# A change to a kernel

A Trainium2 kernel in raw Bass. Each change is traced through the code before it is run; then its result is given, and at the end why.

## The inputs

From the reference program:

~~~python
D_MODEL = 1024
BATCH = 1
SEQ = 512
DEPTH = 2
MIX_WIDTH = D_MODEL
CONV_A_WIDTH = MIX_WIDTH // 4
DIFF_WIDTH = MIX_WIDTH // 2
CONF_WIDTH = MIX_WIDTH - CONV_A_WIDTH - DIFF_WIDTH
N_DIFF_HEADS = 4
DIFF_HEAD_DIM = DIFF_WIDTH // (2 * N_DIFF_HEADS)
DIFF_V_DIM = 2 * DIFF_HEAD_DIM
SHORT_CONV_K = 3
CONF_CONV_K = 31
ROPE_THETA = 10000.0
Q_BLOCK = 128
FFN_HIDDEN = -(-8 * D_MODEL // (3 * 256)) * 256
RMS_EPS = 1e-6
LN_EPS = 1e-5
IN_SPLITS = [CONV_A_WIDTH, CONV_A_WIDTH, CONV_A_WIDTH,
             DIFF_WIDTH, DIFF_WIDTH, DIFF_WIDTH,
             2 * CONF_WIDTH]
IN_WIDTH = sum(IN_SPLITS)
DEPTH_2 = 1
CHUNK = 64
EPS = 1e-6
A_HEADS = 8
A_DK = 128
A_DV = 128
A_QK = A_HEADS * A_DK
A_VW = A_HEADS * A_DV
CONV_K = 4
A_CONV_CH = 2 * A_QK + A_VW
B_HEADS = 16
B_DH = 64
B_W = B_HEADS * B_DH
BAND_CHUNKS = 8
BAND_LEN = (BAND_CHUNKS + 1) * CHUNK
MAX_REL = 256
N_REL = (CHUNK - 1) + MAX_REL + 1
MEM_LEN = 256
M_HEADS = 4
M_DH = D_MODEL // M_HEADS
def setup_inputs(seed=0):
    out = dict(first_inputs(seed))
    for name, value in second_inputs(seed + 1).items():
        if name != "x":
            out[name + "_2"] = value
    return out
def setup_inputs(seed=0):
    import zlib
    import numpy as np
    out = dict(_drawn_inputs(seed))
    spreads = {}
    factors = {'glu_b': 4.56,
     'conf_ln_g': 4.948,
     'conf_ln_b': 4.841,
     'diff_subln_g': 3.403,
     'ffn_norm_g': 2.713,
     'norm_mix_2': 4.711,
     'head_norm_2': 8.0,
     'norm_xattn_2': 8.0,
     'norm_mem_2': 8.0,
     'norm_ffn_2': 15.004,
     'norm_final_2': 7.963}
    for name, (base, spread) in spreads.items():
        noise = np.random.default_rng([zlib.crc32(name.encode()), seed]).standard_normal(out[name].shape)
        drawn = base * np.exp(spread * noise) if base else spread * noise
        out[name] = __import__('jax').numpy.asarray(drawn.astype(out[name].dtype))
    for name, factor in factors.items():
        out[name] = (out[name] * factor).astype(out[name].dtype)
    return out
~~~

## The kernel

This version passes the check below. Parts that the changes do not touch are left out, as marked.

~~~python
import math
from contextlib import ExitStack
import numpy as np
import concourse.bass as bass
from concourse import mybir
F32 = mybir.dt.float32
F32R = mybir.dt.float32r
I32 = mybir.dt.int32
ALU = mybir.AluOpType
ACT = mybir.ActivationFunctionType
AX = mybir.AxisListType.X
P = 128
S = 512
# ... lines 14 to 17 left out
HALF = FC // 2
# ... lines 19 to 74 left out
def memory(nc, ctx):
# ... lines 76 to 86 left out
    def run(off, limit, *named):
        out = []
        for name, shape in named:
            t, off = at(name, shape, off, F32, limit)
            out.append(t)
        return out
    m.X = sb("X", [P, DC, S])
    m.HH = sb("HH", [P, DC, S], F32R)
    m.HL = sb("HL", [P, DC, S], F32R)
    m.WR = [sb(f"WR{i}", [P, 2048]) for i in range(2)]
    m.WH = [sb(f"WH{i}", [P, 2048], F32R) for i in range(2)]
    m.WL = [sb(f"WL{i}", [P, 2048], F32R) for i in range(2)]
    con_off = cur[0]
    m.CON = sb("CON", [P, NCON])
    lam_off = (cur[0] + VEC["lam0"] * 4 + 31) // 32 * 32
    m.VECS = sb("VECS", [P, NVEC + 8])
    m.RSTD = sb("RSTD", [P, S])
    m.RCOL = sb("RCOL", [P, 4])
    m.STAT = [sb(f"STAT{i}", [P, S]) for i in range(2)]
    m.SQ = [sb(f"SQ{i}", [P, S]) for i in range(2)]
    m.SMALL = sb("SMALL", [P, 256])
    m.NEWT = sb("NEWT", [P, 4])
    g0 = cur[0]
    b0 = end // 64 * 64 - 2 * HALF * S * 4
    m.BH, b1 = at("BH", [P, HALF, S], b0, F32R)
    m.BL, _ = at("BL", [P, HALF, S], b1, F32R)
    m.PB = [ctx.enter_context(nc.psum_tensor(f"PB{i}", [P, S], F32)) for i in range(8)]
    tail0, tail1 = b0 + 8 * S * 4, b1 + 8 * S * 4
    m.POSI, _ = at("POSI", [P, S], b0 + 10 * S * 4, I32)
    m.POSF, m.ANG, m.KF = run(tail1, end, ("POSF", [P, S]), ("ANG", [P, S]), ("KF", [P, S]))
    qr2, qr3 = at("qr2", [P, S], b0 + 10 * S * 4)[0], at("qr3", [P, S], b1 + 10 * S * 4)[0]
    m.COS, m.SIN = run(g0, b0, ("COS", [P, S]), ("SIN", [P, S]))
    g1 = g0 + 4096
    names = [("qr0", [P, S]), ("qr1", [P, S]), ("Q", [P, 4, S]), ("K", [P, 4, S]), ("VT", [P, 4, S]), ("cx", [P, 2 + S]),
             ("cp0", [P, 30 + S]), ("cp1", [P, 30 + S]), ("cc0", [P, S]), ("cc1", [P, S]), ("ct", [P, S]), ("sm", [P, 96]), ("rcos", [P, S])]
    names += [(f"pa{i}{n}", [P, S]) for i in range(3) for n in range(2)]
    m.qr0, m.qr1, m.Q, m.K, m.VT, m.cx, cp0, cp1, cc0, cc1, m.ct, m.sm, rcos, *pa = run(g1, b0, *names)
    pa += run(tail1, end, ("pa30", [P, S]), ("pa31", [P, S]))
    m.RCOS, m.RSIN, m.R2 = rcos, m.ct, rcos
    m.qr, m.cp, m.cc, m.cacc = (m.qr0, m.qr1, qr2, qr3), (cp0, cp1), (cc0, cc1), m.qr0
    m.pa = [pa[2 * i:2 * i + 2] for i in range(4)]
# ... lines 128 to 134 stand in the diff
    for g in range(2):
        dn += [(f"UT{g}", [P, 2, S]), (f"WT{g}", [P, 2, S]), (f"PT{g}", [P, 2, S]), (f"QD{g}", [P, 2, S]),
               (f"KD{g}", [P, 2, S]), (f"EL{g}", [P, 2, 8])]
    dn += [("ZZ1", [P, S]), ("ZZ", [P, S]), ("TT", [P, S]), ("YY", [P, S])]
    for i in range(2):
        dn += [(f"UM{i}", [P, S]), (f"bk{i}", [P, S]), (f"bv{i}", [P, S])]
    dn += [("z0", [P, S]), ("z1", [P, S]), ("DT", [P, S])]
    off, spot = d0, {}
    for name, shape in dn:
        spot[name] = off
        off += (int(np.prod(shape[1:])) * 4 + 31) // 32 * 32
    assert off <= end, off - end
    t = {name: at(name, shape, spot[name])[0] for name, shape in dn if not name.endswith("place")}
    m.O, m.RC, m.l2c, m.zc = (t[n] for n in ("O", "RC", "l2c", "zc"))
    causal = con_off + 4 * C_CAUS
    m.UU, m.SS = ([t[n], at(n + "1", [P, 2, P], causal + 1024 * i, F32, con_off + 4 * C_INCL)[0]] for i, n in enumerate(("UU", "SS")))
    m.UT, m.WT, m.PT, m.QD, m.KD, m.EL = ([t[f"{n}{g}"] for g in range(2)] for n in ("UT", "WT", "PT", "QD", "KD", "EL"))
    m.DT = t["DT"]
    m.ZZ = [t["ZZ"], t["ZZ1"]]
    m.TT = [t["TT"], at("TT1", [P, S], spot["Rplace"])[0]]
    m.YY = [t["YY"], at("YY1", [P, S], con_off + 4 * C_RST)[0]]
    m.UM, m.bk, m.bv, m.zs = ([t[f"{n}{i}"] for i in range(2)] for n in ("UM", "bk", "bv", "z"))
# ... lines 157 to 165 stand in the diff
    m.OH, _ = at("OH", [P, DC, S], spot["UT0"], F32R, spot["KD0"])
    mem_off = b0 - 8 * 256 * 4 - 1056
    m.MT, m.mr, m.mc = run(mem_off, b0, ("MT", [P, 8, 256]), ("mr", [P, 256]), ("mc", [P, 4]))
    m.ML, _ = at("ML", [P, 8, 256], mem_off, F32R)
    s0 = g0 + 16384
    names = []
    for i in range(2):
        names += [(f"QB{i}", [P, S]), (f"KB{i}", [P, S]), (f"VB{i}", [P, 4, 256])]
    names += [(f"b{n}{i}{j}", [P, S]) for i in range(2) for j in range(2) for n in "tp"]
    names += [("bsm", [P, 32])]
    t = dict(zip([n for n, _ in names], run(s0, mem_off, *names)))
    m.QB, m.KB, m.VB = ([t[f"{n}B{i}"] for i in range(2)] for n in "QKV")
    m.bt, m.bp = ([[t[f"b{n}{i}{j}"] for j in range(2)] for i in range(2)] for n in "tp")
    m.bsm = t["bsm"]
    bo0, = run(tail0, b1, ("bo0", [P, S]))
    bo1, = run(tail1, end, ("bo1", [P, S]))
    m.bo = (bo0, bo1)
    m.R1, = run(s0, mem_off, ("R1", [P, S]))
    m.SGB = m.X
    m.MH, kk0 = at("MH", [P, 8, 256], g0 + 8192, F32R)
    m.QX, = run(g0, g0 + 8192, ("QX", [P, 4, S]))
    names = [("KK", [P, 8, 256]), ("VV", [P, 2, D]), ("xsm", [P, 64])]
    for i in range(2):
        names += [(f"xp{i}", [P, 2, 256]), (f"xpt{i}", [P, 2, S])]
    t = dict(zip([n for n, _ in names], run(kk0, mem_off, *names)))
    m.KK, m.VV, m.xsm = t["KK"], t["VV"], t["xsm"]
    m.xp, m.xpt = ([t[f"{n}{i}"] for i in range(2)] for n in ("xp", "xpt"))
    xo0, = run(tail0, b1, ("xo0", [P, 2, S]))
    xo1, = run(tail1, end, ("xo1", [P, 2, S]))
    m.xo = (xo0, xo1)
    return m
KINDS = {
    "wload": (), "consts": (), "split": ("A:whi", "G:wlo"), "splitd": ("A:whi", "A:wneg"), "mm": (), "memload": (), "bias": ("G:bias",),
    "gain": ("A:hh", "V:hl"), "sq0": ("A:sq0",), "sq": ("A:sq", "V:acc"), "res": ("V:res",),
# ... lines 200 to 207 left out
    "score": (), "smax": ("V:smax0", "V:smax1"), "sexp": ("A:sexp",), "snorm": ("V:snorm",),
    "strans": ("A:strans",), "spv": ("A:spv",), "hnorm": ("V:hnorm",),
    "ffn": ("V:ff1", "A:ff2", "V:ff3", "V:ff"),
    "gg": ("V:gg",),
    "padz": ("V:padz",), "rs2": ("V:rcol", "V:c1"),
    "gates1": ("V:ab", "A:beta"), "soft1": ("V:dtb", "A:edt", "A:alog"), "soft2": ("V:udt", "A:ldt"), "soft3": (),
    "gates3": ("V:dcum", "V:rg", "V:rlast", "A:reg", "A:rdec"),
    "gates4": ("A:rct",), "gates5": ("A:rhi", "V:rlo"),
    "nt": ("V:nt",), "dq1": ("V:dq1",), "dq2": ("V:dq2",), "dq3": ("A:dq3",),
    "p1": ("A:p1q",), "p2": ("A:pks",), "peq": ("V:peq",), "prow": (), "p4": ("V:p4a", "V:p4", "A:pdec"), "p4n": ("V:pkn",), "p4d": ("V:pdn",),
    "p5": (), "p6": ("V:psq",), "p6v": ("A:pbv",),
    "p8": (), "p9": ("V:pbk", "A:pkd"), "p11": (), "p12": ("V:pum",), "p13": (),
    "p14": ("V:ppt",), "p15": ("V:pqd", "V:pel"),
    "i1": ("V:iz0", "V:iz"), "i2": ("A:it",), "i3": ("V:iy",), "i4": (),
    "i6z": ("V:izn",), "i7u": (), "i7w": (), "i8u": ("A:iut",), "i8w": ("A:iwt",),
    "c1": ("V:c1u",), "c2": (), "c3a": (), "c3": ("A:c3",), "c4": ("V:c4",),
    "za": ("V:za1",), "zact": ("A:za",), "zg": ("V:zg1", "V:zg"), "ga": ("V:ga1",), "gact": ("A:ga",), "ya": ("V:ya",),
    "bqin": ("V:bq",), "bkin": ("V:bkk",), "bvin": ("A:bv",), "bsc": ("V:bmax",), "bscore": (), "bexp": ("A:bexp",),
    "bnorm": ("V:bnorm",), "btrans": ("A:btrans",), "bpv": ("A:bpv",),
    "gb": ("V:gb1",), "gbact": ("A:gb",), "ysum": ("V:ys1", "V:ysum"), "yop": ("A:hh", "V:hl"),
    "mssq0": ("A:mssq0",), "mssq": ("A:mssq", "V:macc"), "mop": ("A:bh", "V:blv"),
    "mkin": ("V:mk",), "mvin": ("A:mv",), "mqin": ("V:mq",), "xscore": (), "xmax": ("V:xmax",), "xexp": ("A:xexp",), "xnorm": ("V:xnorm",),
    "xtrans": (), "xcopy": ("A:xc0", "A:xc1"), "xpv": ("A:xpv",),
    "finv": ("V:finv",), "out": (),
    "away": (), "back": (),
}
SHARED = {
    "rope_tab_v": "rt1 rt3 rt5", "rope_tab_a": "rt2 rt4", "lambda_v": "lam1 lam gg", "glu_v": "glu1 glu2 glu", "ln_v": "lnsub lnmul ssq2",
    "rotate_v": "rcos rsin rots rot", "short_v": "sh1 sh2 sh3 sh4a sh4", "smax_v": "smax0 smax1", "squares_a": "ssq ssqa ssqb",
    "ffn_v": "ff1 ff3 ff", "gates_v": "rcol c1 ab dtb udt dcum rg rlast rlo", "gates_a": "beta edt alog ldt reg rdec rct rhi",
    "conv_v": "dq1 dq2 padz", "prepare_a": "p1q pks pdec pbv pkd", "prepare_v": "peq pkn psq p4a p4 pdn pbk pum ppt pqd pel",
    "invert_v": "iz0 iz iy izn", "invert_a": "it iut iwt", "scan_v": "c1u c4", "zgate_v": "za1 zg1 zg",
    "band_in_v": "bq bkk", "ysum_v": "ys1 ysum", "xcopy_a": "xc0 xc1",
# ... lines 241 to 246 stand in the diff
    out = []
    for l in range(LAYERS):
        out += [(f"w_in{l}", i, 8, 256) for i in range(11)] + [(f"w_out{l}", i, 8, 256) for i in range(4)]
        for hf in range(2):
            out += [(f"w_gu{l}{hf}", i, 8, 256) for i in range(11)] + [(f"w_dn{l}{hf}", i, HALF, 128) for i in range(8)]
    out += [("ab2", 0, 8, 128)]
    qkv, za, ga = ([(n, i, 8, 256) for i in range(c)] for n, c in (("qkv2", 12), ("za2", 4), ("ga2", 4)))
    gb, mixed = iter([("gb2", i, 8, 256) for i in range(4)]), []
    for i, x in enumerate(qkv):
        mixed += [x] + [next(gb) for _ in range(GATES_AFTER.get(i + 1, 0))] + (za[0:1] if i == 8 else [])
    out += mixed + za[1:2] + ga[0:2] + za[2:3] + ga[2:4] + za[3:4]
    out += list(gb) + [("wa2", i, 8, 256) for i in range(4)]
    for i in range(8):
        out += [("qk2", i, 8, 256)]
        if i % 2 == 0:
            out += [("vb2", i // 2, 8, 256)]
    for n in ("wb2", "wo2"):
        out += [(n, i, 8, 256) for i in range(4)]
    out += [(n, i, 8, 256) for n, i in MEMORY_UNITS] + [("mo2", i, 8, 256) for i in range(4)]
    for hf in range(2):
        out += [(f"w_gu2{hf}", i, 8, 256) for i in range(11)] + [(f"w_dn2{hf}", i, HALF, 128) for i in range(8)]
    return out
def by_dma(unit):
    return unit[0] in ("w_in0", "w_in1") and unit[1] >= (4 if unit[0] == "w_in0" else 2)
ROUGH = {
    "score": [("T", 0.1, 0.43)], "smax": [("V", 0.3, 0.28)], "sexp": [("A", 0.7, 0.23)], "snorm": [("V", 0.5, 0.14)],
    "strans": [("T", 0.1, 0.11), ("A", 0.2, 0.12)], "spv": [("T", 0.1, 0.22), ("A", 0.3, 0)], "hnorm": [("V", 0.8, 0)],
    "ssq": [("A", 0.7, 0)], "ssq2": [("A", 1.3, 0), ("V", 0.8, 0)], "colsum": [("T", 0.9, 0)], "rsqrt": [("V", 2.3, 0)],
    "diag": [("V", 0.8, 0)], "spread": [("T", 0.9, 0)], "settle": [("A", 0.7, 0)], "opv": [("A", 0.7, 0), ("V", 0.7, 0)],
    "opg": [("A", 0.7, 0), ("G", 1.3, 0)], "tap": [("V", 0.8, 0)], "lnsum": [("T", 1.8, 0)], "lnsub": [("V", 1.5, 0)],
    "glu": [("V", 2.7, 0)], "lam": [("V", 0.9, 0)], "lnmul": [("V", 1.4, 0)], "lnact": [("A", 1.9, 0)], "scaled": [("V", 1.4, 0)], "r2": [("A", 0.6, 0)], "qkin": [("A", 0.6, 0)], "vin": [("A", 0.5, 0)],
    "rot": [("T", 0.9, 0), ("V", 1.5, 0)], "sh1": [("V", 0.9, 0)], "sh2": [("V", 0.8, 0)], "sh3": [("V", 2.2, 0)], "sh4": [("V", 1.5, 0)],
    "res": [("V", 0.7, 0)], "gain": [("A", 0.7, 0), ("V", 0.8, 0)], "sq0": [("A", 0.7, 0)], "sq": [("A", 0.7, 0), ("V", 0.8, 0)],
# ... lines 280 to 289 left out
    "ga": [("V", 0.7, 0)], "gact": [("A", 0.65, 0)], "gb": [("V", 0.7, 0)], "gbact": [("A", 0.65, 0)], "ya": [("V", 0.7, 0)], "bqin": [("V", 0.7, 0)], "bkin": [("V", 0.7, 0)], "bvin": [("A", 0.5, 0)],
# ... lines 291 to 297 left out
class Clock:
# ... lines 299 to 308 left out
    def run(self, engine, us, after):
        start = max(self.free[engine], after)
        self.free[engine] = start + us
        return self.free[engine]
class Room:
    def __init__(self, i):
        self.i, self.held, self.after, self.turn = i, False, [], 0
    def free(self, *after):
        self.after, self.held = list(after), False
# ... lines 318 to 335 left out
        self.b, self.after, self.n, self.time = room.i, after, None, 0.0
# ... lines 337 to 343 left out
class Order:
# ... lines 345 to 358 left out
    def pass_time(self, kind, key, given):
# ... lines 360 to 364 left out
        if kind == "mm":
# ... lines 366 to 368 left out
            t = ends["T"] = c.run("T", len(ks) * (1 if part else 2) * cols * 0.000445, t)
        if kind in ("split", "splitd"):
            t = c.known(self.unit_end[key[0] - 2].done) if key[0] >= 2 else 0.0
            ends["A"] = c.run("A", 2.0 if kind == "split" else 4.0, t)
            if kind == "split":
                ends["G"] = c.run("G", 6.3, ends["A"])
# ... lines 375 to 377 left out
        elif kind != "mm":
            n = key[-1] + 1 if kind in BY_BLOCK else 0
            for engine, fixed, each in ROUGH.get(kind, ()):
                t = ends[engine] = c.run(engine, fixed + each * n, t)
# ... lines 382 to 406 left out
        clock.lane, clock.weaving, before = it[0], it[1] > 0, clock.steps
# ... lines 408 to 429 left out
def order(m):
# ... lines 431 to 471 left out
    def opening(name, op, ks, early):
# ... lines 473 to 478 left out
        for n, (u, j) in enumerate(jobs):
# ... lines 480 to 483 left out
            for part in range(2):
                yield from span(u, j, part, 0, early, True, op=op, tile=tiles[n][1], mode="F", n=S, ks=ks)
        for (u, j), (room, t) in zip(jobs, tiles):
            for part in range(2):
                yield from span(u, j, part, early, len(ks), True, op=op, tile=t, mode="F", n=S, ks=ks)
# ... lines 489 to 494 left out
    def unit(name, op, mode="F", n=S, blocks=4, ks=None, fine=False, ring=None):
# ... lines 496 to 532 left out
    class Follow:
        def __init__(self, site, sums, gain=None):
            self.site, self.sums, self.gain = site, sums, gain
            self.op, self.toks = Operand(m.HH, m.HL, 8), [None] * len(sums)
# ... lines 537 to 542 left out
        def squares(self, c, x):
            for i, (acc, after, scale) in enumerate(self.sums):
                scale = scale(c) if scale else 1.0
                if c == 0:
                    step("sq0", self.site, i, acc=acc, x=x, after=after, scale=scale)
                    self.toks[i] = at("sq0", self.site, i)
                else:
                    q = sqring.take()
                    step("sq", self.site, i, c, acc=acc, x=x, q=q.i, after=q.after, scale=scale, prev=self.toks[i])
                    self.toks[i] = at("acc", self.site, i, c)
                    q.free(self.toks[i])
    def gained(site, op, c, gain, x):
        step("gain", site, c, gain=gain(c), x=x, after=hfree[0])
        op.hi[c], op.lo[c] = at("hh", site, c), at("hl", site, c)
# ... lines 557 to 560 left out
    def rsqrt(key, t, j0, n, col, scale, eps, after=(), sums=None, extra=None):
        step("rsqrt", *key, tile=t, j0=j0, n=n, col=col, scale=scale, eps=eps, after=after, sums=sums, extra=extra)
        return at("rsqrt", *key)
    def spread(key, room, col, nb, tok, after=()):
# ... lines 565 to 571 left out
    def settle(key, room, t, dst, nb, after=()):
# ... lines 573 to 596 left out
    def rnorm(key, srcs, toks, col, scale, eps, nb=4, after=(), sums=None, extra=None):
# ... lines 598 to 613 left out
        rc = rsqrt(key, t, 0, nb, col, scale, eps, after, sums, extra)
# ... lines 615 to 617 left out
    def residual(name, nunits, op, fo=None, ks=None, next_to=None, fine=False, early=None):
        toks = []
        for u in range(nunits - 1 if early else nunits):
            for x in opening(name, op, ks, early) if early and u == 0 else unit(name, op, ks=ks, fine=fine):
# ... lines 622 to 662 left out
    def block1(l, fo, then):
# ... lines 664 to 673 left out
        early = [abreast(w, xs)] if l == 0 else []
# ... lines 675 to 677 left out
        early.append(tiles)
        if l == 0:
            step("consts")
        for j in range(2):
            if j == len(early):
                it = unit(w, xs, ring=fbank)
                early.append([next(it), next(it)])
                drain(it)
            (room0, t0), (room1, t1) = early[j]
# ... lines 687 to 839 left out
        def mixed():
            hfree[0] = now("T")
            got["fo"] = follow(f"ffn{l}", gain_of(f"ffn_g{l}"))
            yield from residual(f"w_out{l}", 4, ys, got["fo"], ks=[0, 2, 3, 6, 7, 1, 4, 5], fine=True, early=5)
        weave(clock, lane(heads_in(0), heads_in(1), short_conv(), mixed()), 0.4, *lanes, (conv_taps(), FILTER_LEAD))
        return ffn(l, got["fo"], m.ff1, then)
    def deltanet(fo, res_toks):
# ... lines 847 to 854 left out
        def gates():
# ... lines 856 to 859 left out
            pe("colsum", "st", "two1", tile=t, src=m.S2, tok=fo.toks[1], nb=4, j0=4)
# ... lines 861 to 897 left out
        cfree = {n + str(i): f for n in "qkv" for i in range(2)}
# ... lines 899 to 929 left out
        def convolutions():
            for h in range(8):
                for j in range(3):
                    while (h, j) not in pad_of:
                        yield
                    yield from until((read[j], h - 2))
                    pd = pad_of[h, j]
                    for k in (3, 2, 1, 0):
                        step("dq2", h, j, k, pad=pd.i, tok=at("dq1", h, j), c_after=cfree["qkv"[j] + str(h % 2)])
# ... lines 939 to 942 left out
                    curved[j].add(h)
# ... lines 944 to 951 left out
        def curves_a():
            for c in range(DC):
                while c not in ga_in:
                    yield
                step("gact", c, tok=at("ga1", c))
# ... lines 957 to 959 left out
        def prepare(h):
# ... lines 961 to 981 left out
            yield from until((curved[0], h), (curved[2], h))
# ... lines 983 to 1017 left out
        def invert(h):
# ... lines 1019 to 1049 left out
            yield from until((prepared, h))
# ... lines 1051 to 1106 left out
        def gate(gi, which=(0, 1)):
# ... lines 1108 to 1114 left out
                room, t = yield from rnorm(("zn", h), [m.O[:, h, :]], [otok[h]], m.zc[:, 4 * j:4 * j + 4], 1.0 / P, 0.0,
                                           extra=m.SMALL[:, 192 + 4 * h:196 + 4 * h])
                yield
                step("zg", h, tile=t)
                room.free(at("zg1", h))
                z_after[j] = [at("zg", h)]
                otok[h] = at("zg", h)
                gated_heads.add(h)
                yield
        def gate_tiles(n):
            for _ in range(n):
                fr = now()
                itg = unit("ga2", xs, fine=True)
                for _ in range(2):
                    room, t = yield from tiles_of(itg)
                    c = len(ga_in)
                    ga_in.add(c)
                    step("ga", c, tile=t, after=fr)
                    room.free(at("ga1", c))
                    yield
                drain(itg)
        ready, prepared, inverted, scanned, gated, gated_heads = (set() for _ in range(6))
        curved, read = [set() for _ in "qkv"], [set() for _ in "qkv"]
        def until(*conditions):
            while not all(n < 0 or n in done for done, n in conditions):
                yield
        def due(*signals):
            while clock.known(list(signals)) > max(clock.lane, clock.free["T"]):
                yield
        def products():
            for h in range(8):
                yield from project(h)
                if h == 5:
                    yield from za_tiles(0)
# ... lines 1149 to 1156 stand in the diff
            yield from gate_tiles(2)
            yield from until((gated, 2))
            yield from za_tiles(3)
            yield from band_gate()
            c = 0
            for u in range(3):
                for x in opening("wa2", ys, list(range(8)), 6) if u == 0 else unit("wa2", ys, fine=True):
                    if x is None:
                        yield
                        continue
                    room, t = x
                    while c not in ga_out:
                        yield
                    step("ya", c, tile=t)
                    room.free(at("ya", c))
                    c += 1
                    yield
        def preparations():
            for h in range(8):
                yield from until((curved[1], h), (inverted, h - 2), (scanned, h // 2 - 2))
                yield from due(at("dq3", h, 1))
                yield from prepare(h)
                prepared.add(h)
        def inversions(i):
            for h in range(i, 8, 2):
                yield from until((ready, h))
                yield from invert(h)
                inverted.add(h)
        def scans():
            for g in range(4):
                yield from until((inverted, 2 * g), (inverted, 2 * g + 1))
                yield from scan(g)
                scanned.add(g)
        def gatings():
            for g in range(3):
                yield from until((scanned, g))
                yield from gate(g)
                gated.add(g)
            yield from until((scanned, 3))
            yield from gate(3, (0,))
        def last_gating():
            yield from until((scanned, 3))
            yield from gate(3, (1,))
        ys = Operand(m.OH, m.BL, 8)
        def operands():
            yield from until((scanned, 2), (inverted, 7))
            after = halves["store0"] + half_after[0] + half_after[1]
            for h in range(8):
                yield from until((gated_heads, h))
# ... lines 1206 to 1256 left out
        def together(kind, n, c, qb, j, after=()):
# ... lines 1258 to 1326 left out
    def gated_sum(xs, ys, f_mem):
# ... lines 1328 to 1334 left out
        out = Operand(m.HH, m.HL, 8)
        c = 0
        for u in range(4):
            for room, t in unit("wb2", ys):
                step("ysum", c, tile=t)
                room.free(at("ys1", c))
                step("yop", "y", c, after=hread)
                out.hi[c], out.lo[c] = at("hh", "y", c), at("hl", "y", c)
# ... lines 1343 to 1470 left out
    def follow_last():
        step("gg")
        return Follow("two", [(m.RSTD, now("V"), None), (m.S2, now(), gain_of("final_g"))], lambda c: m.SMALL[:, 48 + c:49 + c])
# ... lines 1474 to 1500 left out
        self.engine, self.sems, self.reached = engine, sems, {}
# ... lines 1502 to 1522 left out
def f32(ap):
    return ap.bitcast(F32)
# ... lines 1525 to 1530 left out
    PB = m.PB
# ... lines 1532 to 1779 left out
def scalar_program(nc, m, o, sems):
    a, at = nc.scalar, o.at
    ae = Waits(a, sems)
    PB = m.PB
    vec = lambda name, j=0: m.VECS[:, VEC[name] + j:VEC[name] + j + 1]
    norms = lambda h, j: m.SMALL[:, 64 + 16 * (h % 2) + 4 * j:68 + 16 * (h % 2) + 4 * j]
    for kind, key, w in o.steps:
        if kind in ("split", "splitd"):
# ... lines 1788 to 1792 left out
            a.activation(m.WH[u % 2][:, 0:n], m.WR[u % 2][:, 0:n], ACT.Copy).then_inc(sems["whi"], 1)
            if kind == "splitd":
                ae.wait_ge(*at("whi", u))
                a.activation(m.WL[u % 2][:, 0:n], f32(m.WH[u % 2][:, 0:n]), ACT.Copy, scale=-1.0).then_inc(sems["wneg"], 1)
# ... lines 1797 to 1799 left out
        elif kind == "gain":
# ... lines 1801 to 1807 left out
            a.activation(m.HH[:, c, :], m.X[:, c, :], ACT.Copy, scale=w["gain"]).then_inc(sems["hh"], 1)
        elif kind == "sq0":
            ae.wait_ge(*w["x"])
            ae.all(w["after"])
            a.activation(w["acc"][:], m.X[:, 0, :], ACT.Square, scale=w["scale"]).then_inc(sems["sq0"], 1)
        elif kind == "sq":
# ... lines 1814 to 1816 left out
            a.activation(m.SQ[w["q"]][:], m.X[:, c, :], ACT.Square, scale=w["scale"]).then_inc(sems["sq"], 1)
        elif kind in ("opv", "opg"):
# ... lines 1819 to 1821 left out
            a.activation(high[:, w["c"], :], w["src"], ACT.Copy).then_inc(sems["bh"], 1)
# ... lines 1823 to 1831 left out
        elif kind == "settle":
# ... lines 1833 to 1835 left out
            a.activation(w["dst"][:, 0:n], PB[w["tile"].b][:, 0:n], ACT.Copy).then_inc(sems["settle"], 1)
# ... lines 1837 to 1850 left out
        elif kind == "lnact":
            l, j = key
            ae.wait_ge(*at("lnmul", l))
            a.activation(m.cc[j][:], m.cc[j][:], ACT.Silu, bias=vec(f"ln_b{l}", j), scale=vec(f"ln_g{l}", j)).then_inc(sems["lnact"], 1)
        elif kind == "qkin":
# ... lines 1856 to 1858 left out
            a.activation(m.qr[w["q"]][:], PB[w["tile"].b][:], ACT.Copy, scale=0.125 if name == "q" else 1.0).then_inc(sems["qkin"], 1)
# ... lines 1860 to 1863 left out
        elif kind == "vin":
# ... lines 1865 to 1868 left out
            a.activation(m.VT[:, b, 256 * p:256 * p + 256], PB[w["tile"].b][:, 0:256], ACT.Copy, scale=m.RCOL[:, b:b + 1]).then_inc(sems["vin"], 1)
        elif kind == "sexp":
# ... lines 1871 to 1873 left out
            for j in range(2):
                ae.wait_ge(*at(f"smax{j}", *key))
                ins = a.activation(m.pa[i][j][:, 0:n], m.pa[i][j][:, 0:n], ACT.Exp, bias=m.sm[:, 16 * i + j:16 * i + j + 1], scale=-1.0,
                                   accum_out=sums[j])
            ins.then_inc(sems["sexp"], 1)
        elif kind == "strans":
# ... lines 1880 to 1882 left out
            a.activation(m.pa[w["i"]][1][:, 0:n], PB[w["tile"].b][:, 0:n], ACT.Copy).then_inc(sems["strans"], 1)
        elif kind == "spv":
# ... lines 1885 to 1887 left out
            a.activation(m.ao[h % 2][:, qb * P:(qb + 1) * P], PB[w["tile"].b][:, 0:P], ACT.Copy).then_inc(sems["spv"], 1)
# ... lines 1889 to 1907 left out
        elif kind == "gates4":
            ae.wait_ge(*w["tile"].done)
            a.activation(m.RC[:], PB[w["tile"].b][:].rearrange("p (b q r) -> p b q r", b=4, q=4)[:, :, :, 0:8], ACT.Copy).then_inc(sems["rct"], 1)
        elif kind == "gates5":
            ae.wait_ge(*at("rg"))
            a.activation(m.RHL[0:32, :], m.R[0:32, :], ACT.Copy)
            a.activation(m.RHL[64:96, :], m.R[64:96, :], ACT.Copy).then_inc(sems["rhi"], 1)
# ... lines 1915 to 1933 left out
        elif kind == "p6v":
            h, = key
            ae.wait_ge(*w["tile"].done)
            ae.wait_ge(*at("psq", h))
            ae.all(w["after"])
            for i in range(4):
                ins = a.activation(blk(m.bv[h % 2], i), blk(PB[w["tile"].b], i), ACT.Copy, scale=norms(h, 2)[:, i:i + 1])
            ins.then_inc(sems["pbv"], 1)
        elif kind == "p9":
            h, = key
            g = (h // 2) % 2
            ae.wait_ge(*at("pbk", h))
            ae.all(w["st_after"])
            for i in range(4):
                ins = a.activation(m.KD[g][:, h % 2, i * P:(i + 1) * P], blk(PB[w["tile"].b], i), ACT.Copy, scale=norms(h, 3)[:, i:i + 1])
            ins.then_inc(sems["pkd"], 1)
        elif kind == "i2":
            ae.wait_ge(*w["tile"].done)
            ae.all(w["after"])
            a.activation(m.TT[key[0] % 2][:], PB[w["tile"].b][:], ACT.Copy).then_inc(sems["it"], 1)
        elif kind in ("i8u", "i8w"):
            h, = key
            ae.wait_ge(*w["tile"].done)
            ae.all(w["after"])
            dst, name = (m.UT, "iut") if kind == "i8u" else (m.WT, "iwt")
            a.activation(dst[(h // 2) % 2][:, h % 2, :], PB[w["tile"].b][:], ACT.Copy).then_inc(sems[name], 1)
        elif kind == "c3":
            gi, pair = key
            ae.wait_ge(*w["tile"].done)
            ae.all(w["after"])
            a.activation(m.O[:, 2 * gi:2 * gi + 2, P * pair:P * pair + P], PB[w["tile"].b][:, 0:256].rearrange("p (h q) -> p h q", q=P),
                         ACT.Copy).then_inc(sems["c3"], 1)
        elif kind == "zact":
            h, = key
            ae.wait_ge(*at("za1", h))
            a.activation(m.zs[h % 2][:], m.zs[h % 2][:], ACT.Silu).then_inc(sems["za"], 1)
# ... lines 1970 to 1976 stand in the diff
            ae.all(w["after"])
            a.activation(m.VB[p % 2][:, j, :], PB[w["tile"].b][:, 0:256], ACT.Copy, scale=m.RCOL[:, j:j + 1]).then_inc(sems["bv"], 1)
        elif kind == "bexp":
            c, i, qb = key
            s0, n = 8 * (2 * i + w["j"]), P * (qb + 1)
            ae.wait_ge(*at("bmax", *key))
            a.activation(m.bp[i][w["j"]][:, 0:n], m.bp[i][w["j"]][:, 0:n], ACT.Exp, bias=m.bsm[:, s0:s0 + 1], scale=-1.0,
                         accum_out=m.bsm[:, s0 + 2:s0 + 3]).then_inc(sems["bexp"], 1)
        elif kind == "btrans":
            c, i, qb = key
            n = P * (qb + 1)
            ae.wait_ge(*w["tile"].done)
            a.activation(m.bp[i][w["j"]][:, 0:n], PB[w["tile"].b][:, 0:n], ACT.Copy).then_inc(sems["btrans"], 1)
        elif kind == "bpv":
            c, qb = key
            ae.wait_ge(*w["tiles"][0].done)
            ae.all(w["after"])
            a.activation(m.bo[c % 2][:, qb * P:(qb + 1) * P], PB[w["tiles"][0].b][:, 0:P], ACT.Copy).then_inc(sems["bpv"], 1)
        elif kind == "gbact":
            c, = key
            ae.wait_ge(*at("gb1", c))
            a.activation(m.SGB[:, c, :], m.SGB[:, c, :], ACT.Tanh, scale=0.5).then_inc(sems["gb"], 1)
        elif kind == "yop":
# ... lines 2000 to 2006 stand in the diff
            a.activation(m.mr[:], m.MT[:, 0, :], ACT.Square).then_inc(sems["mssq0"], 1)
        elif kind == "mssq":
            c, = key
            ae.all(w["after"])
            a.activation(m.SQ[w["q"]][:, 0:256], m.MT[:, c, :], ACT.Square).then_inc(sems["mssq"], 1)
        elif kind == "mop":
            _, c = key
            ae.wait_ge("memt", 16)
            ae.all(w["after"])
            a.activation(m.MH[:, c, :], m.MT[:, c, :], ACT.Copy, scale=vec("nmem2", c)).then_inc(sems["bh"], 1)
        elif kind == "mvin":
            u, j = key
            ae.wait_ge(*w["tile"].done)
            ae.wait_ge(*at("rsqrt", "mem"))
            ae.all(w["after"])
            a.activation(m.VV[:, j, 256 * u:256 * u + 256], PB[w["tile"].b][:, 0:256], ACT.Copy, scale=m.mc[:, j:j + 1]).then_inc(sems["mv"], 1)
        elif kind == "xexp":
            h, qb = key
            i, j = h % 2, qb % 2
            s0 = 32 * i + 16 * j
            ae.wait_ge(*at("xmax", *key))
            a.activation(m.xp[i][:, j, :], PB[w["tile"].b][:, 0:256], ACT.Exp, bias=m.xsm[:, s0 + 1:s0 + 2], scale=1.0 / 16,
                         accum_out=m.xsm[:, s0 + 2:s0 + 3]).then_inc(sems["xexp"], 1)
        elif kind == "xcopy":
            h, = key
            ae.wait_ge(*w["tiles"][1].done)
            ae.all(w["after"])
            for k, t in enumerate(w["tiles"]):
                a.activation(m.xpt[h % 2][:, k, :], PB[t.b][:], ACT.Copy).then_inc(sems[f"xc{k}"], 1)
        elif kind == "xpv":
            h, k = key
            ae.wait_ge(*w["tile"].done)
            ae.all(w["after"])
            a.activation(m.xo[h % 2][:, k, :], PB[w["tile"].b][:], ACT.Copy).then_inc(sems["xpv"], 1)
def vector_program(nc, m, o, sems):
# ... lines 2042 to 2044 left out
    PB = m.PB
# ... lines 2046 to 2051 left out
    def times_rstd(dst, t, name, bank_cols=S):
        ve.wait_ge(*t.done)
        v.tensor_tensor(dst, PB[t.b][:, 0:bank_cols], m.RSTD[:], ALU.mult).then_inc(sems[name], 1)
# ... lines 2055 to 2071 left out
    for kind, key, w in o.steps:
# ... lines 2073 to 2075 left out
        elif kind == "gain":
            site, c = key
            ve.wait_ge(*w["x"])
            ve.wait_ge(*at("hh", *key))
# ... lines 2080 to 2083 left out
            v.scalar_tensor_tensor(m.HL[:, c, :], m.X[:, c, :], w["gain"], f32(m.HH[:, c, :]), ALU.mult, ALU.subtract).then_inc(sems["hl"], 1)
# ... lines 2085 to 2089 left out
        elif kind == "opv":
            ve.wait_ge(*at("bh", *key))
            high = w["hi"] if "hi" in w else m.BH
            v.tensor_tensor(m.BL[:, w["c"], :], w["src"], f32(high[:, w["c"], :]), ALU.subtract).then_inc(sems["blv"], 1)
# ... lines 2094 to 2102 left out
        elif kind == "rsqrt":
# ... lines 2104 to 2108 left out
            if w["extra"] is not None:
                dv.link(v.scalar_tensor_tensor(x, bank[:, j0:j0 + n], w["scale"], w["extra"], ALU.mult, ALU.add))
            elif w["sums"] is None:
                dv.link(v.tensor_scalar(x, bank[:, j0:j0 + n], w["scale"], w["eps"], ALU.mult, ALU.add))
            else:
                dv.link(v.scalar_tensor_tensor(w["sums"], w["sums"], w["eps"], w["sums"], ALU.mult, ALU.mult))
                dv.wait()
                dv.link(v.scalar_tensor_tensor(x, bank[:, j0:j0 + n], w["scale"], w["sums"], ALU.mult, ALU.add))
# ... lines 2117 to 2124 left out
        elif kind == "angles":
# ... lines 2126 to 2136 left out
            dv.link(v.tensor_scalar(m.KF[:], m.KF[:], magic, None, ALU.subtract))
# ... lines 2138 to 2153 left out
        elif kind == "lam":
# ... lines 2155 to 2166 left out
            dv.link(v.tensor_tensor(sm[:, b + 4:b + 5], sm[:, b + 3:b + 4], sm[:, b + 2:b + 3], ALU.subtract))
# ... lines 2168 to 2170 left out
        elif kind == "glu":
# ... lines 2172 to 2176 left out
            times_rstd(cp[:, 30:30 + S], w["tiles"][0], "glu1")
            ve.all(w["ct_after"])
            times_rstd(m.ct[:], w["tiles"][1], "glu2")
# ... lines 2180 to 2238 left out
        elif kind == "sh4":
            l, j = key
            ve.all(w["after"])
            times_rstd(m.ct[:], w["tile"], "sh4a")
# ... lines 2243 to 2271 left out
        elif kind == "ffn":
# ... lines 2273 to 2275 left out
            times_rstd(s1[:], w["tiles"][0], "ff1")
            times_rstd(s2[:], w["tiles"][1], "ff3")
# ... lines 2278 to 2303 left out
        elif kind == "gates1":
            ve.wait_ge(*at("settle", "st", "two"))
            ve.all(w["after"])
            times_rstd(m.UM[0][:], w["tile"], "ab")
# ... lines 2308 to 2315 left out
        elif kind == "soft3":
            ve.wait_ge(*at("udt"))
            dv.link(v.scalar_tensor_tensor(m.ZZ[1][:], m.ZZ[0][:], -1.0, m.ZZ[1][:], ALU.add, ALU.subtract))
# ... lines 2319 to 2323 left out
            dv.link(v.tensor_tensor(m.YY[0][:], m.YY[0][:], m.ZZ[1][:], ALU.subtract))
            dv.wait()
            dv.link(v.tensor_scalar(m.YY[0][:], m.YY[0][:], m.SMALL[:, 41:42], None, ALU.mult))
        elif kind == "gates3":
# ... lines 2328 to 2332 left out
            v.tensor_tensor(chunked(m.bk[0][96:128, :]), last[:, :, 63:64].broadcast_to([32, 8, 64]), last, ALU.subtract).then_inc(sems["rlast"], 1)
        elif kind == "gates5":
# ... lines 2335 to 2337 left out
            dv.link(v.tensor_tensor(m.RHL[32:64, :], m.R[0:32, :], f32(m.RHL[0:32, :]), ALU.subtract))
            v.tensor_tensor(m.RHL[96:128, :], m.R[64:96, :], f32(m.RHL[64:96, :]), ALU.subtract).then_inc(sems["rlo"], 1)
# ... lines 2340 to 2344 left out
        elif kind == "dq1":
# ... lines 2346 to 2348 left out
            times_rstd(m.pad[w["pad"]][:, 3:3 + S], w["tile"], "dq1")
# ... lines 2350 to 2360 left out
        elif kind == "p4":
# ... lines 2362 to 2366 left out
            v.tensor_tensor(v4(bank[:]), v4(bank[:]), m.RC[:, :, 0, h:h + 1].broadcast_to([P, 4, P]), ALU.subtract).then_inc(sems["p4a"], 1)
# ... lines 2368 to 2426 left out
        elif kind == "i1":
# ... lines 2428 to 2433 left out
            v.tensor_tensor(z, over_blocks(ident), z, ALU.subtract).then_inc(sems["iz"], 1)
# ... lines 2435 to 2439 left out
        elif kind == "i6z":
            ve.wait_ge(*w["tile"].done)
            z = m.ZZ[key[0] % 2]
            v.tensor_tensor(z[:], z[:], PB[w["tile"].b][:], ALU.subtract).then_inc(sems["izn"], 1)
        elif kind == "c1":
            gi, n = key
            rows, bl = slice(64 * (n % 2), 64 * (n % 2) + 64), n // 2
            ve.wait_ge(*at("iut", 2 * gi + 1))
            ve.all(w["after"])
            if n == 0:
                v.tensor_copy(m.UU[0][rows, :, :], m.UT[gi % 2][rows, :, 0:P]).then_inc(sems["c1u"], 1)
                continue
            ve.wait_ge(*w["tile"].done)
            v.tensor_tensor(m.UU[bl % 2][rows, :, :], m.UT[gi % 2][rows, :, bl * P:(bl + 1) * P],
                            PB[w["tile"].b][rows, 0:256].rearrange("p (h q) -> p h q", q=P), ALU.subtract).then_inc(sems["c1u"], 1)
        elif kind == "c4":
            gi, n = key
            ve.wait_ge(*w["tile"].done)
            ve.wait_ge(*at("pel", 2 * gi + 1))
            old, new = m.SS[n % 2], m.SS[(n + 1) % 2]
            if n == 0:
                v.tensor_copy(new[:], PB[w["tile"].b][:, 0:256].rearrange("p (h q) -> p h q", q=P)).then_inc(sems["c4"], 1)
                continue
            for i in range(2):
                ins = v.scalar_tensor_tensor(new[:, i, :], old[:, i, :], m.EL[gi % 2][:, i, n:n + 1], blk(PB[w["tile"].b], i), ALU.mult, ALU.add)
            ins.then_inc(sems["c4"], 1)
        elif kind == "za":
            h, = key
            ve.all(w["after"])
            times_rstd(m.zs[h % 2][:], w["tile"], "za1")
        elif kind == "zg":
            h, = key
            ve.wait_ge(*w["tile"].done)
            v.scalar_tensor_tensor(m.O[:, h, :], m.O[:, h, :], vec("hn2"), PB[w["tile"].b][:], ALU.mult, ALU.mult).then_inc(sems["zg1"], 1)
            ve.wait_ge(*at("zg1", h))
            ve.wait_ge(*at("za", h))
            v.tensor_tensor(m.O[:, h, :], m.O[:, h, :], m.zs[h % 2][:], ALU.mult).then_inc(sems["zg"], 1)
# ... lines 2477 to 2488 stand in the diff
            ve.all(w["after"])
            v.scalar_tensor_tensor(m.QB[c % 2][:], PB[w["tile"].b][:], 0.125, m.RSTD[:], ALU.mult, ALU.mult).then_inc(sems["bq"], 1)
        elif kind == "bkin":
            c, = key
            times_rstd(m.KB[c % 2][:], w["tile"], "bkk")
        elif kind == "bsc":
            c, i, qb = key
            s0, n = 8 * (2 * i + w["j"]), P * (qb + 1)
            ve.wait_ge(*w["tile"].done)
            ve.wait_ge(*at("bias", c, i))
            ve.all(w["after"])
            v.tensor_tensor_reduce(m.bp[i][w["j"]][:, 0:n], PB[w["tile"].b][:, 0:n], m.bt[i][c % 2][:, 384 - qb * P:S], -1.0, 3.0e38, ALU.add, ALU.min,
                                   m.bsm[:, s0:s0 + 1]).then_inc(sems["bmax"], 1)
        elif kind == "bnorm":
            c, i, qb = key
            s0, n, p = 8 * (2 * i + w["j"]), P * (qb + 1), m.bp[i][w["j"]]
            ve.wait_ge(*at("bexp", *key))
            dv.link(v.reciprocal(m.bsm[:, s0 + 3:s0 + 4], m.bsm[:, s0 + 2:s0 + 3]))
            dv.wait()
            v.tensor_scalar(p[:, 0:n], p[:, 0:n], m.bsm[:, s0 + 3:s0 + 4], None, ALU.mult).then_inc(sems["bnorm"], 1)
        elif kind == "gb":
            c, = key
            ve.all(w["after"])
            ve.wait_ge("away", 16 * DC)
            times_rstd(m.SGB[:, c, :], w["tile"], "gb1")
        elif kind == "ysum":
            c, = key
            ve.wait_ge(*w["tile"].done)
# ... lines 2517 to 2527 stand in the diff
            ve.wait_ge(*at("mssq", c))
            v.tensor_tensor(m.mr[:], m.mr[:], m.SQ[w["q"]][:, 0:256], ALU.add).then_inc(sems["macc"], 1)
        elif kind == "mop":
            _, c = key
            ve.wait_ge(*at("bh", *key))
            v.scalar_tensor_tensor(m.ML[:, c, :], m.MT[:, c, :], vec("nmem2", c), f32(m.MH[:, c, :]), ALU.mult, ALU.subtract).then_inc(sems["blv"], 1)
        elif kind == "mkin":
            c, = key
            ve.wait_ge(*w["tile"].done)
            ve.wait_ge(*at("settle", "mem"))
            ve.all(w["after"])
            v.tensor_tensor(m.KK[:, c, :], PB[w["tile"].b][:, 0:256], m.mr[:], ALU.mult).then_inc(sems["mk"], 1)
        elif kind == "mqin":
            c, = key
            ve.wait_ge(*w["r"])
            ve.all(w["after"])
            times_rstd(m.QX[:, c % 4, :], w["tile"], "mq")
        elif kind == "xmax":
            h, qb = key
            s0 = 32 * (h % 2) + 16 * (qb % 2)
            ve.wait_ge(*w["tile"].done)
            ve.all(w["after"])
            dv.link(v.tensor_reduce(m.xsm[:, s0:s0 + 1], PB[w["tile"].b][:, 0:256], AX, ALU.max))
            dv.wait()
            v.tensor_scalar(m.xsm[:, s0 + 1:s0 + 2], m.xsm[:, s0:s0 + 1], -1.0 / 16, None, ALU.mult).then_inc(sems["xmax"], 1)
        elif kind == "xnorm":
            h, qb = key
            i, j = h % 2, qb % 2
            s0 = 32 * i + 16 * j
            ve.wait_ge(*at("xexp", *key))
            dv.link(v.reciprocal(m.xsm[:, s0 + 3:s0 + 4], m.xsm[:, s0 + 2:s0 + 3]))
            dv.wait()
            v.tensor_scalar(m.xp[i][:, j, :], m.xp[i][:, j, :], m.xsm[:, s0 + 3:s0 + 4], None, ALU.mult).then_inc(sems["xnorm"], 1)
# ... lines 2561 to 2564 left out
def gpsimd_program(nc, m, o, sems):
# ... lines 2566 to 2568 left out
    for kind, key, w in o.steps:
        if kind == "split":
# ... lines 2571 to 2573 left out
            for a in range(0, n, 256):
                part = slice(a, min(a + 256, n))
                ins = g.tensor_tensor(m.WL[u % 2][:, part], m.WR[u % 2][:, part], f32(m.WH[u % 2][:, part]), ALU.subtract)
# ... lines 2577 to 2585 left out
        elif kind == "opg":
            ge.wait_ge(*at("bh", *key))
            high = w["hi"] if "hi" in w else m.BH
            g.tensor_tensor(m.BL[:, w["c"], :], w["src"], f32(high[:, w["c"], :]), ALU.subtract).then_inc(sems["blg"], 1)
# ... lines 2590 to 2600 left out
def sync_program(nc, m, o, sems, d):
# ... lines 2602 to 2621 left out
    for kind, key, w in o.steps:
# ... lines 2623 to 2635 left out
        elif kind == "back":
            c, = key
            se.wait_ge("away", 16 * DC)
            se.wait_ge(*at("ysum", c))
# ... lines 2640 to 2654 left out
        sems = {n: ctx.enter_context(nc.semaphore(f"s_{n}")) for n in names}
# ... lines 2656 to 2742 left out
~~~

## The check

Each version is built for the chip and then run in the instruction-level simulator with its race detector on. The run must end, and the outputs must be finite and agree with the reference within bounds. A version can fail by a data race, a semaphore race, a deadlock, NaN or inf, wrong values, a read of memory that it has not written, or a refusal by the build. The simulator fills memory that was never written with NaN and refuses most reads of bytes that still belong to an earlier tile.

## Change 1, to the kernel above

~~~diff
--- before.py
+++ after.py
@@ -128,7 +128,7 @@
     m.ao = run(tail0, b1, ("ao0", [P, S]), ("ao1", [P, S]))
     m.ff1 = run(g1, b0, ("ff1a", [P, S]), ("ff1b", [P, S]), ("ff1c", [P, S]))
     m.ff2 = run(g0, b0, ("ff2a", [P, S]), ("ff2b", [P, S]), ("ff2c", [P, S]))
-    m.S2, = run(g0 + 3 * 4096, b0, ("S2", [P, S]))
+    m.S2, = run(g0 + 5 * 2048, b0, ("S2", [P, S]))
     d0 = g0 + 16512
     dn = [("O", [P, 8, S]), ("Rplace", [P, S]), ("idplace", [P, P]), ("UU", [P, 2, P]), ("SS", [P, 2, P]),
           ("RC", [P, 4, 4, 8]), ("l2c", [P, 8]), ("zc", [P, 8])]
@@ -157,9 +157,8 @@
     m.R, _ = at("R", [P, S], spot["Rplace"])
     m.IDR, _ = at("IDr", [P, P], spot["idplace"], F32R)
     m.RHL, _ = at("RHLr", [P, S], lam_off, F32R)
-    early = [("pad0", [P, 3 + S]), ("pad1", [P, 3 + S])]
-    early += [(f"c{n}{i}", [P, S]) for i in range(2) for n in "qkv"]
-    pad0, pad1, *cs = run(g0, d0, *early)
+    early = [(f"c{n}{i}", [P, S]) for i in range(2) for n in "qkv"] + [("pad0", [P, 3 + S]), ("pad1", [P, 3 + S])]
+    *cs, pad0, pad1 = run(g0, d0, *early)
     m.pad = (pad0, pad1)
     m.cqkv = [cs[0:3], cs[3:6]]
     m.SGA, = run(g0, d0, ("SGA", [P, DC, S]))
@@ -241,6 +240,7 @@
 }
 SEMAPHORE = {name: shared for shared, names in SHARED.items() for name in names.split()}
 GATES_AFTER = {2: 1, 4: 1, 6: 1}
+SLOT = (0, 1, 2, 6, 3, 4, 5, 7)
 MEMORY_UNITS = [("mk2", 0), ("mk2", 1), ("mq2", 0), ("mk2", 2), ("mk2", 3), ("mq2", 1), ("mv2", 0), ("mv2", 1), ("mq2", 2), ("mq2", 3),
                 ("mv2", 2), ("mv2", 3)]
 def units():
@@ -1149,8 +1149,10 @@
                 if h == 7:
                     yield from until((gated, 0))
                     yield from za_tiles(1)
-            yield from until((prepared, 6), *((curved[j], 7) for j in range(3)))
-            yield from gate_tiles(2)
+            yield from until((prepared, 6))
+            yield from gate_tiles(1)
+            yield from until(*((curved[j], 7) for j in range(3)))
+            yield from gate_tiles(1)
             yield from until((gated, 1))
             yield from za_tiles(2)
             yield from until((prepared, 7))
@@ -1970,7 +1972,7 @@
         elif kind == "gact":
             c, = key
             ae.wait_ge(*at("ga1", c))
-            a.activation(m.SGA[:, c, :], m.SGA[:, c, :], ACT.Tanh, scale=0.5).then_inc(sems["ga"], 1)
+            a.activation(m.SGA[:, SLOT[c], :], m.SGA[:, SLOT[c], :], ACT.Tanh, scale=0.5).then_inc(sems["ga"], 1)
         elif kind == "bvin":
             p, j = key
             ae.wait_ge(*w["tile"].done)
@@ -2000,7 +2002,7 @@
             _, c = key
             ae.wait_ge(*at("ysum", c))
             ae.all(w["after"])
-            a.activation(m.HH[:, c, :], m.SGA[:, c, :], ACT.Copy, scale=0.5).then_inc(sems["hh"], 1)
+            a.activation(m.HH[:, c, :], m.SGA[:, SLOT[c], :], ACT.Copy, scale=0.5).then_inc(sems["hh"], 1)
         elif kind == "mssq0":
             ae.all(w["after"])
             ae.wait_ge("memt", 16)
@@ -2477,12 +2479,12 @@
         elif kind == "ga":
             c, = key
             ve.all(w["after"])
-            times_rstd(m.SGA[:, c, :], w["tile"], "ga1")
+            times_rstd(m.SGA[:, SLOT[c], :], w["tile"], "ga1")
         elif kind == "ya":
             c, = key
             ve.wait_ge(*w["tile"].done)
             ve.wait_ge(*at("ga", c))
-            v.scalar_tensor_tensor(m.SGA[:, c, :], m.SGA[:, c, :], 1.0, PB[w["tile"].b][:], ALU.add, ALU.mult).then_inc(sems["ya"], 1)
+            v.scalar_tensor_tensor(m.SGA[:, SLOT[c], :], m.SGA[:, SLOT[c], :], 1.0, PB[w["tile"].b][:], ALU.add, ALU.mult).then_inc(sems["ya"], 1)
         elif kind == "bqin":
             c, = key
             ve.wait_ge(*w["tile"].done)
@@ -2517,11 +2519,11 @@
             ve.wait_ge(*at("gb", c))
             v.scalar_tensor_tensor(m.SGB[:, c, :], m.SGB[:, c, :], 1.0, PB[w["tile"].b][:], ALU.add, ALU.mult).then_inc(sems["ys1"], 1)
             ve.wait_ge(*at("ys1", c))
-            v.tensor_tensor(m.SGA[:, c, :], m.SGA[:, c, :], m.SGB[:, c, :], ALU.add).then_inc(sems["ysum"], 1)
+            v.tensor_tensor(m.SGA[:, SLOT[c], :], m.SGA[:, SLOT[c], :], m.SGB[:, c, :], ALU.add).then_inc(sems["ysum"], 1)
         elif kind == "yop":
             _, c = key
             ve.wait_ge(*at("hh", *key))
-            v.scalar_tensor_tensor(m.HL[:, c, :], m.SGA[:, c, :], 0.5, f32(m.HH[:, c, :]), ALU.mult, ALU.subtract).then_inc(sems["hl"], 1)
+            v.scalar_tensor_tensor(m.HL[:, c, :], m.SGA[:, SLOT[c], :], 0.5, f32(m.HH[:, c, :]), ALU.mult, ALU.subtract).then_inc(sems["hl"], 1)
         elif kind == "mssq":
             c, = key
             ve.wait_ge(*w["prev"])
~~~

### Trace

1. The hunks in order.
 - `m.S2` moves from byte g0+12288 to g0+10240 (`5 * 2048`), size 2048.
 - `early` is reordered: the six conv outputs come first, then pad0 and pad1. `m.pad` and `m.cqkv` are rebuilt from the new unpacking.
 - `SLOT = (0,1,2,6,3,4,5,7)` is added.
 - `products()`: the first gate unit waits for `(prepared, 6)` only; the second also waits for `curved[j]` to hold 7.
 - `gact`, `yop` (both engines), `ga`, `ya` and `ysum` index SGA by `SLOT[c]`. No semaphore name or PSUM bank changes.

2. New layout. `*cs, pad0, pad1 = run(g0, d0, *early)` gives cs six tensors of 2048 bytes, in the order q0, k0, v0, q1, k1, v1: g0+0, 2048, 4096, 6144, 8192, 10240. They end at 12288. A pad is 515*4 = 2060 bytes, so pad0 is 12288..14348 and, with the 32-byte rounding used for the other offsets, pad1 is 14368..16428. The limit is d0 = g0+16512, so 84 bytes are spare. The old total was 2*2080+12288 = 16448. The comprehension nests i outside n, so `cs[0:3]` is still q0, k0, v0. There is room and the names fit.

3. SGA is 8 slots of 2048 from g0. Slot 0 = q0, 1 = k0, 2 = v0, 3 = q1, 4 = k1, 5 = v1, 6 = pad0 less its last 12 bytes, 7 = 14336..16384 = the tail of pad0 plus most of pad1. By chunk: c=0→q0, 1→k0, 2→v0, 3→pad0, 4→q1, 5→k1, 6→v1, 7→pad1. SLOT is a permutation of 0..7, so no two chunks share bytes.

4. Does the first unit, c = 0 and 1, write bytes that head 7 still needs? `gate_tiles(1)` runs two tiles, `c = len(ga_in)` = 0 then 1, so q0 and k0. Head 7 has h%2 = 1 and uses q1, k1, v1 and the pads. Head 6 was the last user of q0 and k0, and `prepared.add(6)` follows the whole of `prepare(6)`. The order on the machine comes from `fr = now()`, passed as `after=fr` and waited on by `ve.all(w["after"])` in `ga`. Dropping the curved wait here therefore exposes only buffers that head 7 does not touch.

5. The second unit is c = 2 (v0) and c = 3 (pad0). v0 is newly written here; the old first four slots reached only to 8192, while old v0 started at 8256. Could v of head 6 be read after prepare(6)? `prepare(h)` waits for `(curved[2], h)`, and "p6" and "p6v" (`pbv`) are counted in `prepare_a`. `p6v` leaves its result in `m.bv`, a buffer that is not in this area. The body of prepare is left out; the printed names put the read of v there.

6. pad0 at c = 3: its last reader is a `dq2` of head 7. `until(*((curved[j], 7) for j in range(3)))` is passed only after `curved[j].add(h)`, which follows the `dq2` steps in `convolutions()`. The second call takes a fresh `fr = now()`, so those taps are in the wait. Had c = 3 stayed in slot 3, it would have hit q1 before `(prepared, 7)`; `SLOT[3] = 6` avoids that.

7. The last four chunks write q1, k1, v1 and pad1. They come from the later `gate_tiles(2)`, after `yield from until((prepared, 7))`. Head 7's q, k and v have been consumed by then, and the pads were finished at curved 7. The 12 bytes of pad0 in slot 7 raise no new hazard.

8. S2 against the FFN buffers: ff1 runs g0+4096 to g0+4096+6144 = g0+10240 and ff2 ends at g0+6144. S2 starts exactly where ff1c ends. No byte is shared.

9. S2 against the conv area: it now lies exactly on v1, while `colsum` in `gates()` reads it with `src=m.S2`. Can a conv write come first? The old S2, 12288..14336, lay under q1 (10304..12352) and k1 (12352..14400), so q1 and k1 needed that guard before. `cfree = {n + str(i): f for n in "qkv" for i in range(2)}` gives v1 the same initial `f`. Head 1's taps are also issued j = 0, 1, 2, so v1 is first written after q1 and k1 on the same queue; the Trainium skill says the VectorE queue is strict FIFO. The guard is no weaker for v1. The definition of f is left out.

10. Do the pads reach S2? Pads begin at 12288, S2 ends at 12288, so `padz` and `dq1` cannot destroy S2 before colsum. Without the S2 move, pad0 would have sat on it. Below the pads' new place lies Q of block 1 (g0+8192..16384), last used before an entire FFN. q0 at g0 lies on COS, also from block 1, and its first write waits on `f`.

11. The other use of S2: `follow_last` accumulates into it with `now()` as the after token. Its new bytes lie inside MH (g0+8192..16384), as the old ones did, and outside QX (to g0+8192). ff1 and ff2 avoid it, as in step 8.

12. pad1's end, 16428, passes s0 = g0+16384 by 44 bytes, under QB0. QB0 also overlaps O, which starts at g0+16512 and lives until the gated heads are consumed, long after the last tap. The old v1 reached 16448, further than this.

13. Consistency of SLOT: `ga` writes, `gact` transforms, `ya` multiplies, `ysum` adds and both `yop` lines read through the same `SLOT[c]`. HH, HL and SGB keep plain c, so chunk c of the operand still gets chunk c's values. In `ysum` the SGB index is rightly unchanged, since SGB is X. Each op keeps its waits (`ga1`, `ga`, `ys1`, `ysum`, `hh`) by c.

14. Can the split wait hang? Before the second unit, `products` pauses for head 7's convolutions. All projections have been issued by then, and `convolutions` needs `(read[j], 5)`, satisfied by `prepare(5)`. Room is returned by `room.free(at("ga1", c))` before the pause. Weight order ga2 0, ga2 1, za2 2 is unchanged.

15. Weighing: the riskiest accesses are chunk 2 on v0, closed by `(prepared, 6)` with `fr`, and S2 on v1, where by the tap order the guard is no weaker than it was for q1 and k1. No printed line leaves a hole; what remains is the left-out body of prepare and the value of f. The forecast is that the version passes.

Verdict before the run: it passes the check (chance of passing: 86 in 100).

### Result

The version passed the check. It also gave the right result on a Trainium2 chip.

## Why change 1 passed

A near version failed with a data race:

~~~text
RaceCondition: Single-core race (core 0)
READ(S2_107) without proper synchronization with prior op WRITE(pad0_152) which is DVE instruction #946, but this READ is only synchronized with DVE instructions through #945.
Prior Instruction I-18879 : DVE Memset wait:S[s_wlo]>=91 out=[dt.float32@pad0_152_set:[[515, 128], [1, 3]]] mode=Const constant=0 
Current Instruction I-6863 :  PE Matmult wait:S[s_acc]>=42 out=[dt.float32@PB3_set+4:[[512, 128], [1, 1]]] in=[dt.float32@CON_58_set+128:[[2312, 128], [1, 1]], dt.float32@S2_107_set:[[512, 128], [1, 128]]] start_tensor_calc=False stop_tensor_calc=False tile_size=(128, 128) tile_position=(0, 0) 
~~~

From that version to this one:

~~~diff
--- before.py
+++ after.py
@@ -129,5 +129,5 @@
     m.ff1 = run(g1, b0, ("ff1a", [P, S]), ("ff1b", [P, S]), ("ff1c", [P, S]))
     m.ff2 = run(g0, b0, ("ff2a", [P, S]), ("ff2b", [P, S]), ("ff2c", [P, S]))
-    m.S2, = run(g0 + 3 * 4096, b0, ("S2", [P, S]))
+    m.S2, = run(g0 + 5 * 2048, b0, ("S2", [P, S]))
     d0 = g0 + 16512
     dn = [("O", [P, 8, S]), ("Rplace", [P, S]), ("idplace", [P, P]), ("UU", [P, 2, P]), ("SS", [P, 2, P]),
~~~

The easiest place to break was the scratch below `d0`, where `S2` shares bytes with the convolution buffers. Putting the six outputs first moves `pad0` to g0+12288: six tensors of 2048 bytes. The old `S2` started at `g0 + 3 * 4096`, also g0+12288.

The near version's message shows the collision. A DVE Memset writes three columns of `pad0` (instruction #946), and a PE Matmult reads the first 128 columns of `S2`. That read is ordered only with DVE instructions through #945. The Memset is likely the `padz` step, and the Matmult likely the `colsum` with `src=m.S2` and `j0=4`, whose output starts at element 4 of PB3. Its token is `fo.toks[1]`, which need not cover a later clearing of a pad.

`run(g0 + 5 * 2048, ...)` puts `S2` at g0+10240 to 12288. It begins where `ff1c` ends and stops where `pad0` begins. It now lies exactly on `v1`, whose `dq2` taps carry `c_after=cfree["qkv"[j] + str(h % 2)]`, initially the same `f` for every output. What orders those taps after the `colsum` read is not shown.

The rule comes from the message: a write and a read of the same bytes need an order between them.

The trace in hindsight. The forecast was right. Step 10 decided it: it names the collision of `pad0` with the old `S2`, which is the near version's fault. Step 9 supplies the other half only by comparison: the guard is no weaker for `v1` than it was for q1 and k1. One detail of step 5 is false: `p6` signals `psq`, which `SHARED` lists under `prepare_v`; only `pbv` of `p6v` is counted in `prepare_a`. The conclusion of the step does not rest on it.

Step 9 rested on the left-out `f`, steps 5 and 14 on the left-out body of `prepare`, and steps 4 and 6 on the left-out `now()`. The simulator's pass settles these for this check: no race was reported on `S2` against `v1`, on the early gate chunks or on the pads, and the build ended without a cycle. The separate chip run gave the right result; it does not by itself prove each order.

To carry over. When buffers in overlaid scratch are reordered, recompute in bytes which other tensor each now lies on, and check that the first writer there, a small pad clearing included, waits for the last reader of the bytes.
